# A change to a kernel

A Trainium2 kernel in Tile. Each change is traced through the code before it is run; then its result is given, and at the end why.

## The inputs

From the reference program:

~~~python
D_MODEL = 1024
BATCH = 1
SEQ = 256
DEPTH = 2
CHUNK = 64
WINDOW = 128
WIN_CHUNKS = WINDOW // CHUNK
BAND = (WIN_CHUNKS + 1) * CHUNK
HEAD_DIM = 64
ATTN_WIDTH = D_MODEL // 2
N_Q_HEADS = ATTN_WIDTH // HEAD_DIM
N_KV_HEADS = N_Q_HEADS // 4
KV_WIDTH = N_KV_HEADS * HEAD_DIM
LRU_WIDTH = D_MODEL
LRU_BLOCKS = 16
LRU_BLOCK = LRU_WIDTH // LRU_BLOCKS
CONV_WIDTH = 4
LRU_C = 8.0
N_MEM = 256
MEM_HEADS = 4
MEM_WIDTH = D_MODEL // 2
MEM_HEAD_DIM = MEM_WIDTH // MEM_HEADS
N_BRANCH = 3
D_FF = 11 * D_MODEL // 4
EPS = 1e-6
IN_WIDTH = ATTN_WIDTH + 2 * KV_WIDTH + 2 * LRU_WIDTH + MEM_WIDTH + N_BRANCH * D_MODEL
kernel_name = 'hybrid_swa_rglru_memory_macaron'
~~~

The reference program's inputs, by name, type and shape:

~~~text
x: float32 [1, 256, 1024]
mem: float32 [1, 256, 1024]
ffn1_norm: float32 [2, 1024]
ffn1_w_gate: float32 [2, 1024, 2816]
ffn1_w_up: float32 [2, 1024, 2816]
ffn1_w_down: float32 [2, 2816, 1024]
mix_norm: float32 [2, 1024]
w_in: float32 [2, 1024, 6400]
gate_bias: float32 [2, 3072]
attn_sinks: float32 [2, 8]
w_attn_out: float32 [2, 512, 1024]
conv_w: float32 [2, 4, 1024]
conv_b: float32 [2, 1024]
lru_wa: float32 [2, 16, 64, 64]
lru_ba: float32 [2, 1024]
lru_wx: float32 [2, 16, 64, 64]
lru_bx: float32 [2, 1024]
lru_lambda: float32 [2, 1024]
w_lru_out: float32 [2, 1024, 1024]
mem_norm: float32 [2, 1024]
w_mem_kv: float32 [2, 1024, 1024]
w_mem_out: float32 [2, 512, 1024]
w_out: float32 [2, 1024, 1024]
ffn2_norm: float32 [2, 1024]
ffn2_w_gate: float32 [2, 1024, 2816]
ffn2_w_up: float32 [2, 1024, 2816]
ffn2_w_down: float32 [2, 2816, 1024]
final_norm: float32 [1024]
~~~

## The kernel

This version passes the check below.

~~~python
import numpy as np
import concourse.bass as bass
import concourse.bacc as bacc
import concourse.tile as tile
from concourse import mybir
from concourse.bass_utils import run_bass_kernel_spmd
F32 = mybir.dt.float32
F32R = mybir.dt.float32r
I32 = mybir.dt.int32
AF = mybir.ActivationFunctionType
ALU = mybir.AluOpType
AX = mybir.AxisListType
D = 1024
S = 256
DEPTH = 2
KT = D // 128
D_FF = 2816
FT = D_FF // 128
N_MEM = 256
NQ = 8
HB = 8
EPS = 1e-6
BIG = 1e30
NBLK = 2 * 1728
NSLAB = NBLK // HB
WIN_SCALE = 0.125
MEM_SCALE = 128.0 ** -0.5
AHEAD = 3
LOAD_AHEAD = 5
C_Q, C_K, C_V, C_XR, C_YR, C_CQ, C_G = 0, 512, 640, 768, 1792, 2816, 3328
VEC8 = ("ffn1_norm", "mix_norm", "ffn2_norm", "mem_norm", "conv_b", "lru_ba", "lru_bx", "lru_lambda")
def vec_layout():
    off, n = {}, 0
    for l in range(DEPTH):
        for v in VEC8:
            off[v, l] = n
            n += 8
        off["gate_bias", l] = n
        n += 24
        off["conv_w", l] = n
        n += 32
        off["attn_sinks", l] = n
        n += 8
    off["final_norm", 0] = n
    n += 8
    return off, n
VOFF, NVEC = vec_layout()
def cols(c):
    return slice(c, c + 128)
class Halves:
    def __init__(self, t, nm, n=KT):
        self.slots = [t.big(nm, F32R, (128, 4, 2, 256)) for _ in range((n + 3) // 4)]
    def both(self, k):
        return self.slots[k // 4][:, k % 4, :, :].rearrange("p a n -> p (a n)")
    def hi(self, k, n=1):
        return self.part(k, n, 0)
    def lo(self, k, n=1):
        return self.part(k, n, 1)
    def part(self, k, n, i):
        s = self.slots[k // 4]
        return s[:, k % 4, i, :] if n == 1 else s[:, k % 4:k % 4 + n, i, :]
class Trunk:
    def __init__(self, tc, xT, memT, wpack, pk, const, outT):
        self.tc, self.nc = tc, tc.nc
        self.xT, self.memT, self.wpack, self.pkd, self.constd, self.outT = xT, memT, wpack, pk, const, outT
        self.order = []
        self.prepped = 0
        self.wtiles = {}
        self.dmaed = 0
        self.stages = {}
        self.now = 0
        self.tasks = []
        self.uid = 0
    def name(self, s):
        self.uid += 1
        return f"{s}_{self.uid}"
    def pools(self, ctx):
        tc = self.tc
        e = ctx.enter_context
        self.pc = e(tc.tile_pool(name="const", bufs=1))
        self.pbig = e(tc.tile_pool(name="big", bufs=14))
        self.ph4 = e(tc.tile_pool(name="h4", bufs=3))
        self.ps2 = e(tc.tile_pool(name="s2", bufs=4))
        self.ps1 = e(tc.tile_pool(name="s1", bufs=3))
        self.psm = e(tc.tile_pool(name="sm", bufs=2))
        self.pst = e(tc.tile_pool(name="stage", bufs=5))
        self.phl = e(tc.tile_pool(name="hl", bufs=5))
        self.pmm = e(tc.tile_pool(name="mm", bufs=3, space=bass.MemoryType.PSUM))
        self.patt = e(tc.tile_pool(name="att", bufs=2, space=bass.MemoryType.PSUM))
    def big(self, nm, dt=F32, shape=(128, 8, 256)):
        return self.pbig.tile(list(shape), dt, tag="big", name=self.name(nm))
    def h4(self, nm, dt=F32, shape=(128, 4, 256)):
        return self.ph4.tile(list(shape), dt, tag="h4", name=self.name(nm))
    def s2(self, nm, dt=F32, shape=(128, 2, 256)):
        return self.ps2.tile(list(shape), dt, tag="s2", name=self.name(nm))
    def s1(self, nm, dt=F32, shape=(128, 256)):
        return self.ps1.tile(list(shape), dt, tag="s1", name=self.name(nm))
    def sm(self, nm, shape=(128, 4)):
        return self.psm.tile(list(shape), F32, tag="sm_" + nm, name=self.name(nm))
    def mm(self, nm):
        return self.pmm.tile([128, 2, 2, 256], F32, tag="mm", name=self.name(nm))
    def att(self, nm):
        return self.patt.tile([128, 512], F32, tag="att", name=self.name(nm))
    def vec(self, v, l, i=None, n=8):
        o = VOFF[v, l]
        return self.pk[:, o:o + n] if i is None else self.pk[:, o + i:o + i + 1]
    def at(self, delay, fn, *a):
        self.uid += 1
        self.tasks.append((self.now + delay, self.uid, lambda: fn(*a)))
    def tick(self):
        self.now += 1
        while True:
            due = sorted(t for t in self.tasks if t[0] <= self.now)
            if not due:
                return
            self.tasks.remove(due[0])
            due[0][2]()
    def flush(self):
        self.now -= 1
        self.tick()
    def load(self, n=1):
        s = self.dmaed
        self.dmaed += 1
        st = self.pst.tile([128, HB * 128], F32, tag="stage", name=f"st_{s}")
        self.stages[s] = st
        for i in range(n):
            c = slice(i * HB * 128 // n, (i + 1) * HB * 128 // n)
            self.nc.sync.dma_start(st[:, c], self.wpack[s][:, c])
            yield
    def prep(self, n=1):
        nc = self.nc
        s = self.prepped
        self.prepped += 1
        while self.dmaed < min(s + LOAD_AHEAD, NSLAB):
            list(self.load())
        st = self.stages.pop(s)
        hi = self.phl.tile([128, HB * 128], F32R, tag="hi", name=f"whi_{s}")
        lo = self.phl.tile([128, HB * 128], F32R, tag="lo", name=f"wlo_{s}")
        self.wtiles[s] = (hi, lo)
        for i in range(n):
            c = slice(i * HB * 128 // n, (i + 1) * HB * 128 // n)
            nc.scalar.activation(hi[:, c], st[:, c], AF.Copy)
            nc.vector.tensor_tensor(lo[:, c], st[:, c], hi[:, c].bitcast(F32), op=ALU.subtract)
            yield
    def block(self, w, l, rows, cls, n=1):
        i = len(self.order)
        s, j = divmod(i, HB)
        if j == 0:
            while self.prepped <= min(s + AHEAD, NSLAB - 1):
                list(self.prep())
            self.tick()
        for m in range(n):
            self.order.append((w, l, rows, slice(cls.start + 128 * m, cls.start + 128 * m + 128) if n > 1 else cls))
        hi, lo = self.wtiles[s]
        c = slice(j * 128, (j + n) * 128)
        return hi[:, c], lo[:, c]
    def gemm(self, out, blocks, X, ks=None):
        n = len(blocks)
        both = out.rearrange("p a n -> p (a n)")
        for k in range(n) if ks is None else ks:
            hi, lo = self.block(*blocks[k])
            mm = self.nc.tensor.matmul
            mm(both, hi, X.both(k), start=(k == 0), stop=False)
            mm(out[:, 0, :], lo, X.hi(k), start=False, stop=(k == n - 1))
    def pair(self, nm, mk, X):
        ps = self.mm(nm)
        for m in range(2):
            self.gemm(ps[:, m, :, :], mk(m), X)
        return ps
    def singles(self, nm, mk, X):
        mm = self.nc.tensor.matmul
        for m in range(2):
            out = self.mm(nm)[:, 0, 0, :]
            blocks = mk(m)
            for k, b in enumerate(blocks):
                hi, lo = self.block(*b)
                mm(out, hi, X.hi(k), start=(k == 0), stop=False)
                mm(out, hi, X.lo(k), start=False, stop=False)
                mm(out, lo, X.hi(k), start=False, stop=(k == len(blocks) - 1))
            yield m, out
    def two_pairs(self, nm, mk0, mk1, X, start=False):
        ps = [self.mm(nm) for _ in range(2)]
        tiles = [(p[:, m, :, :], mk(m)) for p, mk in zip(ps, (mk0, mk1)) for m in range(2)]
        if start:
            for k in range(KT):
                for out, blocks in tiles:
                    self.gemm(out, blocks, X, [k])
            return ps
        for ks in (range(KT - 2), range(KT - 2, KT)):
            for out, blocks in tiles[:3]:
                self.gemm(out, blocks, X, ks)
        self.gemm(*tiles[3], X)
        return ps
    def join(self, dst, ps, then=None, late=False):
        self.nc.scalar.copy(dst, ps[:, :, 1, :])
        def add():
            self.nc.vector.tensor_tensor(dst, ps[:, :, 0, :], dst, op=ALU.add)
            if then:
                then()
        add() if late else self.at(1, add)
    def split(self, src, X, k, n, delay=None):
        hi = lambda: self.nc.scalar.activation(X.hi(k, n), src, AF.Copy)
        lo = lambda: self.nc.vector.tensor_tensor(X.lo(k, n), src, X.hi(k, n).bitcast(F32), op=ALU.subtract)
        if delay is None:
            hi()
            lo()
        else:
            self.at(delay, hi)
            self.at(delay + 1, lo)
    def rstd_a(self, parts, root=False):
        ps = self.att("stat")
        for t in range(2):
            for i, a in enumerate(parts):
                self.nc.tensor.matmul(ps[:, t:t + 1], a[:, 128 * t:128 * t + 128], self.ones[:, 0:1],
                                      start=(i == 0), stop=(i == len(parts) - 1))
        r, v, t = (self.sm(s, (128, 2)) for s in ("r", "v", "t"))
        V = self.nc.vector
        V.tensor_scalar(v, ps[:, 0:2], 1.0 / D, EPS, op0=ALU.mult, op1=ALU.add)
        if root:
            self.nc.scalar.activation(t, v, AF.Sqrt)
            V.reciprocal(r, t)
        else:
            V.tensor_scalar(t.bitcast(I32), v.bitcast(I32), 1, None, op0=ALU.logical_shift_right)
            V.tensor_scalar(r.bitcast(I32), t.bitcast(I32), -1, 0x5F3759DF, op0=ALU.mult, op1=ALU.add)
        for _ in range(1 if root else 3):
            V.tensor_tensor(t, r, r, op=ALU.mult)
            V.scalar_tensor_tensor(t, t, -0.5, v, op0=ALU.mult, op1=ALU.mult)
            V.scalar_tensor_tensor(r, t, 1.5, r, op0=ALU.add, op1=ALU.mult)
        return r
    def rstd_b(self, r, R=None):
        ps = self.att("rst")
        for t in range(2):
            self.nc.tensor.matmul(ps[:, 128 * t:128 * t + 128], r[:, t:t + 1].to_broadcast([128, 128]), self.ident,
                                  start=True, stop=True)
        if R is not None:
            self.nc.vector.tensor_copy(R, ps[:, 0:256])
        return ps[:, 0:256]
    class Norm:
        def __init__(self, t, vname, l, split=True):
            self.t, self.acc, self.R, self.v, self.l, self.waiting = t, None, None, vname, l, []
            self.xs, self.sq = None, []
            if split:
                self.xs = Halves(t, "xs")
        def hi_tiles(self, x, k0, n):
            for k in range(k0, k0 + n):
                self.t.nc.scalar.activation(self.xs.hi(k), x[:, k, :], AF.Copy, scale=self.t.vec(self.v, self.l, k))
        def lo_tiles(self, x, k0, n):
            for k in range(k0, k0 + n):
                self.t.nc.vector.scalar_tensor_tensor(
                    self.xs.lo(k), x[:, k, :], self.t.vec(self.v, self.l, k), self.xs.hi(k).bitcast(F32),
                    op0=ALU.mult, op1=ALU.subtract)
        def square(self, x, p):
            sq = self.t.s2("sq")
            self.sq.append(sq)
            self.t.nc.scalar.activation(sq, x[:, 2 * p:2 * p + 2, :], AF.Square)
        def add(self):
            t = self.t
            parts = [self.sq[0][:, m, :] for m in range(2)]
            self.sq.pop(0)
            if self.acc is None:
                self.acc = t.ps1.tile([128, 256], F32, tag="acc", name=t.name("acc"), bufs=1)
            else:
                parts = [self.acc] + parts
            a = parts[0]
            for b in parts[1:]:
                t.nc.vector.tensor_tensor(self.acc, a, b, op=ALU.add)
                a = self.acc
        def on_pair(self, x, p):
            t = self.t
            if self.xs is not None:
                t.at(1, self.hi_tiles, x, 2 * p, 2)
                t.at(1 if p == 2 else 2, self.lo_tiles, x, 2 * p, 2)
            t.at(1, self.square, x, p)
            t.at(3, self.add)
        def on_last(self, x, k):
            self.hi_tiles(x, k, 1)
            self.lo_tiles(x, k, 1)
            if k == KT - 1:
                self.t.at(1, self.square, x, 3)
                self.t.at(2, self.add)
        def then(self, a, b):
            self.t.at(a, self.a)
            self.t.at(b, self.b)
        def a(self):
            self.r = self.t.rstd_a([self.acc])
        def b(self):
            self.R = self.t.ps1.tile([128, 256], F32, tag="R", name=self.t.name("R"), bufs=2)
            self.t.rstd_b(self.r, self.R)
            self.R2 = self.R.unsqueeze(1).to_broadcast([128, 2, 256])
            for f in self.waiting:
                f()
        def when(self, f):
            if self.R is None:
                self.waiting.append(f)
            else:
                f()
    def start(self):
        nc = self.nc
        warm = self.sm("warm")
        nc.gpsimd.memset(warm, 1.0)
        nc.scalar.activation(warm, warm, AF.Silu)
        zero = self.s1("zero")
        nc.vector.memset(zero, 0.0)
        ps = self.att("warm")
        for _ in range(9):
            nc.tensor.matmul(ps[:, 0:128], zero[:, 0:128], zero[:, 128:256], start=True, stop=True)
        self.pk = self.pc.tile([128, NVEC], F32, name="pk")
        g = self.pk[:, 0:8]
        self.x = self.big("x")
        n0 = self.Norm(self, "ffn1_norm", 0)
        self.cst = self.pc.tile([128, 640], F32, name="cst")
        self.ones, self.ident, self.dist = self.cst[:, 0:128], self.cst[:, 128:256], self.cst[:, 256:640]
        ld = lambda p: nc.sync.dma_start(self.x[:, 2 * p:2 * p + 2, :], self.xT[:, 2 * p:2 * p + 2, :])
        ld(0)
        nc.scalar.dma_start(g, self.pkd[:, 0:8])
        for p in range(4):
            list(self.load(2))
            if p < 3:
                ld(p + 1)
        list(self.load())
        nc.sync.dma_start(self.cst, self.constd)
        nc.sync.dma_start(self.pk[:, 8:], self.pkd[:, 8:])
        for p in range(4):
            for k in (2 * p, 2 * p + 1):
                if k % 2:
                    nc.vector.tensor_scalar(n0.xs.hi(k), self.x[:, k, :], g[:, k:k + 1], None, op0=ALU.mult)
                else:
                    nc.scalar.activation(n0.xs.hi(k), self.x[:, k, :], AF.Copy, scale=g[:, k:k + 1])
            n0.lo_tiles(self.x, 2 * p, 2)
            list(self.prep(4 if p == 0 else 2))
        for p in range(4):
            self.at(1, n0.square, self.x, p)
            self.at(1 + p // 2, n0.add)
        n0.then(6, 8)
        return n0
    def lru_consts(self):
        nc, V = self.nc, self.nc.vector
        lc = self.pc.tile([128, 10, 8 * DEPTH], F32, name="lc")
        col = iter(range(10))
        t = lambda nm: lc[:, next(col), :]
        y, ab, z, s, s2, w, acc = (t(f"lc{i}") for i in range(7))
        self.cv, self.cvn, self.cv2 = t("cv"), t("cvn"), t("cv2")
        for l in range(DEPTH):
            V.tensor_scalar(y[:, 8 * l:8 * l + 8], self.vec("lru_lambda", l), -1.0, None, op0=ALU.mult)
        N = 9
        def step1():
            V.scalar_tensor_tensor(ab, y, -1.0, y, op0=ALU.mult, op1=ALU.max)
            nc.scalar.activation(z, ab, AF.Exp, scale=-1.0)
        def step2():
            V.tensor_scalar(s, z, 2.0, None, op0=ALU.add)
            V.reciprocal(w, s)
            V.tensor_tensor(s, z, w, op=ALU.mult)
            V.tensor_tensor(s2, s, s, op=ALU.mult)
            V.tensor_scalar(acc, s2, 1.0 / (2 * N + 1), 1.0 / (2 * N - 1), op0=ALU.mult, op1=ALU.add)
        def series(ks):
            for k in ks:
                V.tensor_tensor(acc, acc, s2, op=ALU.mult)
                V.tensor_scalar(acc, acc, 1.0 / (2 * k + 1), None, op0=ALU.add)
        def step3():
            V.tensor_tensor(acc, acc, s, op=ALU.mult)
            V.tensor_scalar(y, y, 0.0, None, op0=ALU.max)
            V.scalar_tensor_tensor(acc, acc, 2.0, y, op0=ALU.mult, op1=ALU.add)
            V.tensor_scalar(self.cv, acc, -8.0, None, op0=ALU.mult)
            V.tensor_scalar(self.cvn, acc, 8.0, None, op0=ALU.mult)
            V.tensor_scalar(self.cv2, acc, -16.0, None, op0=ALU.mult)
        step1()
        self.at(1, step2)
        self.at(3, series, range(N - 2, N - 5, -1))
        self.at(5, series, range(N - 5, N - 8, -1))
        self.at(7, series, range(N - 8, -1, -1))
        self.at(9, step3)
    def load_mem(self):
        self.mem = self.big("mem")
        self.nc.sync.dma_start(self.mem, self.memT)
    def mem_norm(self):
        n = self.Norm(self, "mem_norm", 0, split=False)
        self.load_mem()
        for p in range(4):
            self.at(5 + p, n.square, self.mem, p)
            self.at(6 + p, n.add)
        def b():
            self.Rm = self.pc.tile([128, 256], F32, name="Rm")
            self.rstd_b(n.r, self.Rm)
        self.at(11, n.a)
        self.at(14, b)
    def mem_split(self, l):
        m = self.mem
        n = self.Norm(self, "mem_norm", l)
        for p in range(4):
            mp = m[:, 2 * p:2 * p + 2, :]
            R2 = self.Rm.unsqueeze(1).to_broadcast([128, 2, 256])
            self.at(2 * p, lambda mp=mp: self.nc.vector.tensor_tensor(mp, mp, R2, op=ALU.mult))
            self.at(2 * p + 3, n.hi_tiles, m, 2 * p, 2)
            self.at(2 * p + 4, n.lo_tiles, m, 2 * p, 2)
        self.mn = n.xs
    def ffn(self, l, w, norm, nxt, last=False):
        nc, V = self.nc, self.nc.vector
        h = Halves(self, "h", FT)
        kb = lambda nm, fp: (lambda m: [(f"{w}_{nm}", l, cols(128 * k), cols(128 * (2 * fp + m))) for k in range(KT)])
        def gate(pg):
            g = self.s2("g")
            def rest():
                V.tensor_tensor(g, g, norm.R2, op=ALU.mult)
                self.at(1, lambda: nc.scalar.activation(g, g, AF.Silu))
            self.join(g, pg, lambda: norm.when(rest))
            return g
        def up(pu, g, fp):
            u = self.s2("u")
            if fp == FT // 2 - 1:
                self.join(u, pu, late=True)
                V.tensor_tensor(u, u, g, op=ALU.mult)
                self.at(1, self.split, u, h, 2 * fp, 2)
                return
            def rest():
                self.at(2, lambda: V.tensor_tensor(u, u, g, op=ALU.mult))
                self.split(u, h, 2 * fp, 2, delay=3)
            self.join(u, pu, lambda: norm.when(rest))
        for fp in range(FT // 2):
            if fp == 0:
                pg, pu = self.two_pairs("pgu", kb("w_gate", fp), kb("w_up", fp), norm.xs, start=not self.order)
                g = gate(pg)
            else:
                g = gate(self.pair("pg", kb("w_gate", fp), norm.xs))
                pu = self.pair("pu", kb("w_up", fp), norm.xs)
            up(pu, g, fp)
        n = self.Norm(self, *nxt)
        down = lambda mp: (lambda m: [(f"{w}_w_down", l, cols(128 * f), cols(128 * (2 * mp + m))) for f in range(FT)])
        if last:
            return self.finish(n, norm, down, h)
        for mp in range(4):
            self.half_step(mp, self.pair("pd", down(mp), h), norm, n)
        return n
    def half_step(self, p, ps, norm, n, then=None):
        V = self.nc.vector
        xp = self.x[:, 2 * p:2 * p + 2, :]
        d = self.s2("d")
        self.nc.scalar.copy(d, ps[:, :, 1, :])
        def add():
            V.tensor_tensor(d, ps[:, :, 0, :], d, op=ALU.add)
            V.scalar_tensor_tensor(d, d, 0.5, norm.R2, op0=ALU.mult, op1=ALU.mult)
            if p == 3:
                for m in range(2):
                    V.tensor_tensor(xp[:, m, :], xp[:, m, :], d[:, m, :], op=ALU.add)
                    n.on_last(self.x, 6 + m)
                return
            V.tensor_tensor(xp, xp, d, op=ALU.add)
            n.on_pair(self.x, p)
            if then:
                then(p)
        if p == 3:
            add()
        else:
            self.at(1, add)
    def half_single(self, k, ps, norm):
        V = self.nc.vector
        d = self.s1("d")
        V.scalar_tensor_tensor(d, ps, 0.5, norm.R, op0=ALU.mult, op1=ALU.mult)
        V.tensor_tensor(self.x[:, k, :], self.x[:, k, :], d, op=ALU.add)
    def finish(self, n, norm, down, h):
        nc, V, A, G = self.nc, self.nc.vector, self.nc.scalar, self.nc.gpsimd
        x = self.x
        g = lambda k: self.vec("final_norm", 0, k)
        xg = self.big("xg")
        def gain(p):
            for k in (2 * p, 2 * p + 1):
                A.activation(xg[:, k, :], x[:, k, :], AF.Copy, scale=g(k))
        for mp in range(3):
            self.half_step(mp, self.pair("pd", down(mp), h), norm, n, lambda p: self.at(1, gain, p))
        warm = self.sm("warm")
        A.activation(warm, self.ident[:, 0:4], AF.Sqrt)
        sq = self.s2("sq")
        for m, ps in self.singles("pd", down(3), h):
            xk = x[:, 6 + m, :]
            self.half_single(6 + m, ps, norm)
            V.tensor_tensor(sq[:, m, :], xk, xk, op=ALU.mult)
            if m == 0:
                V.tensor_tensor(n.acc, n.acc, sq[:, 0, :], op=ALU.add)
            A.activation(xg[:, 6 + m, :], xk, AF.Copy, scale=g(6 + m))
        while self.tasks:
            self.tick()
        R = self.rstd_b(self.rstd_a([n.acc, sq[:, 1, :]], root=True)).unsqueeze(1).to_broadcast([128, 2, 256])
        for p in range(4):
            xp = xg[:, 2 * p:2 * p + 2, :]
            V.tensor_tensor(xp, xp, R, op=ALU.mult)
            (nc.sync, nc.scalar)[p % 2].dma_start(self.outT[:, 2 * p:2 * p + 2, :], xp)
    def mem_kv(self, l):
        nc = self.nc
        assert len(self.order) % 4 == 0
        self.mkv = self.big("mkv")
        kT = self.mkv[:, 0:4, :]
        v = self.mkv[:, 4:8, :].rearrange("p (t a) n -> p t (a n)", t=2)
        for p in range(2):
            ps = self.pair("mk", lambda m: [("w_mem_kv", l, cols(128 * k), cols(128 * (2 * p + m)))
                                            for k in range(KT)], self.mn)
            self.join(kT[:, 2 * p:2 * p + 2, :], ps)
        ps = self.mm("mv").rearrange("p t a n -> p t (a n)")
        for k in range(KT):
            hi, lo = self.block("w_mem_kv", l, cols(128 * k), cols(512), n=4)
            for t in range(2):
                xh, xl = (a[:, 128 * t:128 * t + 128] for a in (self.mn.hi(k), self.mn.lo(k)))
                nc.tensor.matmul(ps[:, t, :], xh, hi, start=(k == 0), stop=False)
                nc.tensor.matmul(ps[:, t, :], xh, lo, start=False, stop=False)
                nc.tensor.matmul(ps[:, t, :], xl, hi, start=False, stop=(k == KT - 1))
        for t in range(2):
            nc.scalar.copy(v[:, t, :], ps[:, t, :])
        self.mk, self.mv = kT, v
    def mix(self, l, norm, nxt):
        nc, V, A, G = self.nc, self.nc.vector, self.nc.scalar, self.nc.gpsimd
        w = lambda base, p: (lambda m: [("w_in", l, cols(128 * k), cols(base + 128 * (2 * p + m))) for k in range(KT)])
        sl = lambda p: slice(2 * p, 2 * p + 2)
        xr, xc = self.big("xr"), self.big("xc")
        xcs = Halves(self, "xcs")
        def project(dst, ps):
            mult = lambda: V.tensor_tensor(dst, dst, norm.R2, op=ALU.mult)
            self.join(dst, ps, lambda: norm.when(mult))
        def conv(p, ps):
            project(xr[:, sl(p), :], ps)
            xq = slice(2 * p, 2 * p + 2)
            tap = lambda c, i: self.vec("conv_w", l, 8 * i + c)
            def first():
                for c in (2 * p, 2 * p + 1):
                    A.activation(xc[:, c, :], xr[:, c, :], AF.Identity, scale=tap(c, 3), bias=self.vec("conv_b", l, c))
            def others(c):
                for d in (1, 2, 3):
                    V.scalar_tensor_tensor(xc[:, c, d:], xr[:, c, :256 - d], tap(c, 3 - d), xc[:, c, d:],
                                           op0=ALU.mult, op1=ALU.add)
            self.at(3, first)
            self.at(4, others, 2 * p)
            self.at(5, others, 2 * p + 1)
            self.split(xc[:, xq, :], xcs, 2 * p, 2, delay=6)
        for p in range(4):
            conv(p, self.pair("pxr", w(C_XR, p), norm.xs))
        gi, r = self.big("gi"), self.big("r")
        def lru_gates(p):
            ps = self.mm("lg")
            for i, nm in enumerate(("lru_wa", "lru_wx")):
                for m in range(2):
                    c = 2 * p + m
                    hi, lo = self.block(nm, l, None, ("bd", c))
                    mm = nc.tensor.matmul
                    mm(ps[:, i, m, :], hi, xcs.hi(c), start=True, stop=False)
                    mm(ps[:, i, m, :], hi, xcs.lo(c), start=False, stop=False)
                    mm(ps[:, i, m, :], lo, xcs.hi(c), start=False, stop=True)
            for m in range(2):
                c = 2 * p + m
                A.activation(r[:, c, :], ps[:, 0, m, :], AF.Sigmoid, bias=self.vec("lru_ba", l, c))
                A.activation(gi[:, c, :], ps[:, 1, m, :], AF.Sigmoid, bias=self.vec("lru_bx", l, c))
            V.tensor_tensor(gi[:, sl(p), :], gi[:, sl(p), :], xc[:, sl(p), :], op=ALU.mult)
        kv = self.ps2.tile([128, 2, 256], F32, tag="kv", name=self.name("kv"), bufs=1)
        ps = self.pair("pkv", w(C_K, 0), norm.xs)
        project(kv, ps)
        vt = self.ps1.tile([128, 2, 128], F32, tag="vt", name=self.name("vt"), bufs=1)
        def v_transpose():
            ps = self.att("pvt")
            for t in range(2):
                nc.tensor.transpose(ps[:, 128 * t:128 * t + 128], kv[:, 1, 128 * t:128 * t + 128], self.ident)
            A.copy(vt.rearrange("p a n -> p (a n)"), ps[:, 0:256])
        self.at(4, v_transpose)
        qcq = self.big("qcq")
        for p in range(4):
            if p < 2:
                ps = self.pair("pq", lambda m: [("w_in", l, cols(128 * k), ("q", 2 * p + m)) for k in range(KT)], norm.xs)
            else:
                ps = self.pair("pcq", w(C_CQ, p - 2), norm.xs)
            project(qcq[:, sl(p), :], ps)
            lru_gates(p)
        a, ms = self.big("a"), self.big("ms")
        def decay(c):
            cv = lambda t: t[:, 8 * l + c:8 * l + c + 1]
            e2, nth = self.s1("e2"), self.s1("nth")
            A.activation(e2, r[:, c, :], AF.Exp, scale=cv(self.cv2))
            A.activation(nth, r[:, c, :], AF.Tanh, scale=cv(self.cvn))
            A.activation(a[:, c, :], r[:, c, :], AF.Exp, scale=cv(self.cv))
            V.scalar_tensor_tensor(ms[:, c, :], e2, 1.0, nth, op0=ALU.add, op1=ALU.mult)
            if c % 4 == 3:
                V.tensor_scalar(ms[:, c - 3:c + 1, :], ms[:, c - 3:c + 1, :], 0.0, None, op0=ALU.max)
        out = {}
        self.attention_tasks(l, kv, vt, qcq, out)
        for c in range(KT):
            self.at(1 + c, decay, c)
        T_LRU = 21
        yr = self.big("yr")
        hv = lambda q: slice(4 * q, 4 * q + 4)
        def root(q):
            h = hv(q)
            A.activation(ms[:, h, :], ms[:, h, :], AF.Sqrt)
        def drive(q):
            h = hv(q)
            V.memset(ms[:, h, 0:1], 1.0)
            V.tensor_tensor(ms[:, h, :], ms[:, h, :], gi[:, h, :], op=ALU.mult)
        def scan(c):
            V.tensor_tensor_scan(gi[:, c, :], a[:, c, :], ms[:, c, :], 0.0, op0=ALU.mult, op1=ALU.add)
        def gelu(q):
            A.activation(yr[:, hv(q), :], yr[:, hv(q), :], AF.Gelu_apprx_tanh)
        def gated(q):
            h = hv(q)
            if q == 0:
                out["R"] = Halves(self, "R")
            V.tensor_tensor(yr[:, h, :], yr[:, h, :], gi[:, h, :], op=ALU.mult)
            self.split(yr[:, h, :], out["R"], 4 * q, 4, delay=1)
        t0 = T_LRU
        for q in range(2):
            self.at(t0 + q, root, q)
            self.at(t0 + 2 + q, gelu, q)
            self.at(t0 + 2 + 4 * q, drive, q)
            for i in range(4):
                self.at(t0 + 3 + 4 * q + i // 2, scan, 4 * q + i)
            self.at(t0 + 5 + 4 * q, gated, q)
        for p in range(4):
            ps = self.pair("pyr", w(C_YR, p), norm.xs)
            project(yr[:, sl(p), :], ps)
        gates = []
        def sig(g, p):
            for c in (2 * p, 2 * p + 1):
                A.activation(gates[g][:, c, :], gates[g][:, c, :], AF.Sigmoid, bias=self.vec("gate_bias", l, 8 * g + c))
        for i in range(12):
            if i < 8:
                self.at(t0 + 4 + i, sig, i // 4, i % 4)
        for g in range(3):
            gt = self.big(f"g{g}")
            gates.append(gt)
            for p in range(4):
                ps = self.pair("pgt", w(C_G + 1024 * g, p), norm.xs)
                project(gt[:, sl(p), :], ps)
                if g == 2:
                    self.at(3, sig, g, p)
        xm = Halves(self, "m")
        while any(k not in out for k in "ACR"):
            self.tick()
        for p in range(4):
            acc = None
            for nm, gt, X, n in (("w_attn_out", gates[0], out["A"], 4), ("w_mem_out", gates[2], out["C"], 4),
                                 ("w_lru_out", gates[1], out["R"], KT)):
                rows = (lambda k: ("q", k)) if nm == "w_attn_out" else (lambda k: cols(128 * k))
                mk = lambda m: [(nm, l, rows(k), cols(128 * (2 * p + m))) for k in range(n)]
                t = self.s2("gated")
                if p == 3 and gt is gates[1]:
                    ps = self.pair("pbr", mk, X)
                    A.copy(t, ps[:, :, 1, :])
                    for m in range(2):
                        tm = t[:, m, :]
                        V.tensor_tensor(tm, ps[:, m, 0, :], tm, op=ALU.add)
                        V.tensor_tensor(tm, tm, gt[:, 6 + m, :], op=ALU.mult)
                        V.tensor_tensor(tm, tm, acc[:, m, :], op=ALU.add)
                        self.split(tm, xm, 6 + m, 1)
                    continue
                def gated(t=t, gt=gt, acc=acc, p=p):
                    V.tensor_tensor(t, t, gt[:, sl(p), :], op=ALU.mult)
                    if acc is not None:
                        V.tensor_tensor(t, t, acc, op=ALU.add)
                self.join(t, self.pair("pbr", mk, X), gated)
                acc = t
            if p < 3:
                self.split(acc, xm, 2 * p, 2, delay=2)
        n = self.Norm(self, *nxt)
        wo = lambda p: (lambda m: [("w_out", l, cols(128 * k), cols(128 * (2 * p + m))) for k in range(KT)])
        def add(p, ps):
            xp = self.x[:, sl(p), :]
            if p == 3:
                for m in range(2):
                    for i in range(2):
                        V.tensor_tensor(xp[:, m, :], ps[:, m, i, :], xp[:, m, :], op=ALU.add)
                    n.on_last(self.x, 6 + m)
                return
            for i in range(2):
                V.tensor_tensor(xp, ps[:, :, i, :], xp, op=ALU.add)
            n.on_pair(self.x, p)
        for p, ps in enumerate(self.two_pairs("pwo", wo(0), wo(1), xm)):
            add(p, ps)
        for p in (2, 3):
            add(p, self.pair("pwo", wo(p), xm))
        return n
    def attention_tasks(self, l, kv, vt, qcq, out):
        nc, V, A, T, G = self.nc, self.nc.vector, self.nc.scalar, self.nc.tensor, self.nc.gpsimd
        k = kv[:, 0, :]
        sinks = self.vec("attn_sinks", l)
        st = {}
        def win_scores(qt, g, js):
            n = 128 * (qt + 1)
            qs = slice(128 * qt, 128 * qt + 128)
            gp = slice(64 * g, 64 * g + 64)
            P = self.h4("P") if js[0] == 0 else st["w", qt, g]
            st["w", qt, g] = P
            d = self.dist[:, 0:128] if qt == 0 else self.dist[:, 128:384]
            ps = self.att("ws").rearrange("p (a n) -> p a n", n=n)
            for j in js:
                T.matmul(ps[:, j - js[0], :], qcq[gp, j, qs], k[gp, 0:n], start=True, stop=True)
            for j in js:
                V.scalar_tensor_tensor(P[:, j, 0:n], d, -8.0 * 2.0 ** -(4 * g + j + 1), ps[:, j - js[0], :],
                                       op0=ALU.mult, op1=ALU.add)
        def win_max(qt, g):
            n = 128 * (qt + 1)
            P = st["w", qt, g]
            mx, ng, es, den = (self.sm(s) for s in ("mx", "ng", "es", "den"))
            sk = sinks[:, 4 * g:4 * g + 4]
            V.tensor_reduce(mx, P[:, :, 0:n], axis=AX.X, op=ALU.max)
            V.scalar_tensor_tensor(mx, mx, WIN_SCALE, sk, op0=ALU.mult, op1=ALU.max)
            V.tensor_scalar(ng, mx, -1.0, None, op0=ALU.mult)
            V.tensor_tensor(es, sk, mx, op=ALU.subtract)
            st["w", qt, g] = (P, ng, es, den)
        def win_exp(qt, g):
            n = 128 * (qt + 1)
            P, ng, es, den = st["w", qt, g]
            for j in range(4):
                A.activation(P[:, j, 0:n], P[:, j, 0:n], AF.Exp, scale=WIN_SCALE, bias=ng[:, j:j + 1],
                             accum_out=den[:, j:j + 1])
            A.activation(es, es, AF.Exp)
        def normalise(P, den):
            V.reciprocal(den, den)
            V.tensor_tensor(P, P, den.unsqueeze(2).to_broadcast([128, 4, P.shape[2]]), op=ALU.mult)
        def win_norm(qt, g):
            P, ng, es, den = st["w", qt, g]
            V.tensor_tensor(den, den, es, op=ALU.add)
            normalise(P[:, :, 0:128 * (qt + 1)], den)
            st["w", qt, g] = P
        def win_transpose(qt, g):
            P = st.pop(("w", qt, g))
            if "P0" not in st:
                st["P0"] = self.big("PT0", F32, (128, 2, 4, 256))
                st["P1"] = self.h4("PT1", F32, (128, 2, 4, 128))
            for t in range(qt + 1):
                ps = self.att("wt").rearrange("p (a n) -> p a n", n=128)
                for j in range(4):
                    T.transpose(ps[:, j, :], P[:, j, 128 * t:128 * t + 128], self.ident)
                A.copy(st["P0"][:, g, :, 128 * qt:128 * qt + 128] if t == 0 else st["P1"][:, g, :, :], ps)
        def win_values():
            out["A"] = Halves(self, "A", 4)
            ps = self.mm("wv").rearrange("p a b n -> p (a b) n")
            for j in range(4):
                for t in range(2):
                    for g in range(2):
                        gp = slice(64 * g, 64 * g + 64)
                        if t == 0:
                            T.matmul(ps[gp, j, :], vt[:, 0, gp], st["P0"][:, g, j, :], start=True, stop=False)
                        else:
                            T.matmul(ps[gp, j, 128:256], vt[:, 1, gp], st["P1"][:, g, j, :], start=False, stop=True)
            self.split(ps, out["A"], 0, 4, delay=0)
        def mem_scores(qt):
            qs = slice(128 * qt, 128 * qt + 128)
            ng, den = self.sm("ng"), self.sm("den")
            tiles = []
            for i in range(2):
                ps = self.att("ms").rearrange("p (a n) -> p a n", n=256)
                tiles.append(ps)
                for h in range(2):
                    T.matmul(ps[:, h, :], qcq[:, 4 + 2 * i + h, qs], self.mk[:, 2 * i + h, :], start=True, stop=True)
                V.tensor_reduce(ng[:, 2 * i:2 * i + 2], ps, axis=AX.X, op=ALU.max)
            V.tensor_scalar(ng, ng, -MEM_SCALE, None, op0=ALU.mult)
            st["m", qt] = (tiles, ng, den)
        def mem_exp(qt):
            tiles, ng, den = st["m", qt]
            P = self.h4("P")
            for h in range(4):
                A.activation(P[:, h, :], tiles[h // 2][:, h % 2, :], AF.Exp, scale=MEM_SCALE, bias=ng[:, h:h + 1],
                             accum_out=den[:, h:h + 1])
            st["m", qt] = (P, den)
        def mem_norm(qt):
            P, den = st["m", qt]
            normalise(P, den)
            st["m", qt] = P
        def mem_transpose(qt):
            P = st.pop(("m", qt))
            if "M" not in st:
                st["M"] = self.big("MT", F32, (128, 4, 2, 256))
            for t in range(2):
                ps = self.att("mt").rearrange("p (a n) -> p a n", n=128)
                for h in range(4):
                    T.transpose(ps[:, h, :], P[:, h, 128 * t:128 * t + 128], self.ident)
                A.copy(st["M"][:, :, t, 128 * qt:128 * qt + 128], ps)
        def mem_values():
            out["C"] = Halves(self, "C", 4)
            ps = self.mm("mv").rearrange("p a b n -> p (a b) n")
            for h in range(4):
                for t in range(2):
                    T.matmul(ps[:, h, :], self.mv[:, t, 128 * h:128 * h + 128], st["M"][:, h, t, :],
                             start=(t == 0), stop=(t == 1))
            self.split(ps, out["C"], 0, 4, delay=0)
        for (qt, g), ts in (((0, 0), (1, 3, 4, 7)), ((0, 1), (3, 5, 6, 9)), ((1, 0), (10, 12, 13, 15)),
                            ((1, 1), (13, 15, 16, 18))):
            for i in range(qt + 1):
                self.at(ts[0] + i, win_scores, qt, g, range(2 * i, 2 * i + 2) if qt else range(4))
            self.at(ts[0] + qt, win_max, qt, g)
            for t, f in zip(ts[1:], (win_exp, win_norm, win_transpose)):
                self.at(t, f, qt, g)
        for qt, ts in enumerate(((16, 17, 19, 22), (19, 20, 22, 24))):
            for t, f in zip(ts, (mem_scores, mem_exp, mem_norm, mem_transpose)):
                self.at(t, f, qt)
        self.at(20, win_values)
        self.at(26, mem_values)
    def run(self):
        nc = self.nc
        n = self.start()
        for l in range(DEPTH):
            if l == 0:
                self.at(10, self.mem_norm)
                self.at(26, self.mem_split, 0)
                self.at(32, self.lru_consts)
            else:
                self.at(10, self.load_mem)
                self.at(14, self.mem_split, 1)
            n = self.ffn(l, "ffn1", n, ("mix_norm", l))
            n.then(5, 7)
            self.mem_kv(l)
            n = self.mix(l, n, ("ffn2_norm", l))
            n.then(5, 7)
            last = l + 1 == DEPTH
            n = self.ffn(l, "ffn2", n, ("final_norm", 0, False) if last else ("ffn1_norm", l + 1), last)
            if not last:
                n.then(5, 7)
        assert len(self.order) == NBLK
QROWS = [np.r_[64 * j:64 * j + 64, 256 + 64 * j:256 + 64 * j + 64] for j in range(4)]
def pack_weights(order, inp):
    out = np.zeros((NSLAB, 128, HB, 128), np.float32)
    for i, (w, l, rows, cls) in enumerate(order):
        dst = out[i // HB, :, i % HB, :]
        if rows is None:
            c = cls[1]
            dst[0:64, 0:64] = inp[w][l, 2 * c]
            dst[64:128, 64:128] = inp[w][l, 2 * c + 1]
            continue
        if isinstance(rows, tuple):
            rows = QROWS[rows[1]]
        if isinstance(cls, tuple):
            cls = QROWS[cls[1]]
        dst[...] = inp[w][l][rows, cls]
    return out.reshape(NSLAB, 128, HB * 128)
def pack_vectors(inp):
    pk = np.zeros((128, NVEC), np.float32)
    for (v, l), o in VOFF.items():
        if v == "final_norm":
            a = inp[v].reshape(8, 128).T
        elif v == "attn_sinks":
            a = np.broadcast_to(inp[v][l], (128, 8))
        else:
            a = inp[v][l].reshape(-1, 128).T
        pk[:, o:o + a.shape[1]] = a
    return pk
def constants():
    i = np.arange(256)
    dist = np.abs(i[:, None] - i[None, :]).astype(np.float32)
    qc, kc = i[:, None] // 64, i[None, :] // 64
    dist[(kc > qc) | (kc < qc - 2)] = BIG
    return np.concatenate([np.ones((128, 128)), np.eye(128), dist[:128, :128], dist[128:, :]], axis=1).astype(np.float32)
def feature_major(a):
    return np.ascontiguousarray(a.reshape(S, KT, 128).transpose(2, 1, 0))
def kernel(**inputs):
    from contextlib import ExitStack
    inp = {k: np.asarray(v) for k, v in inputs.items()}
    nc = bacc.Bacc("TRN2", target_bir_lowering=False, num_devices=1)
    d_in = lambda nm, shape: nc.dram_tensor(nm, shape, F32, kind="ExternalInput").ap()
    xT, memT = d_in("xT", (128, KT, S)), d_in("memT", (128, KT, N_MEM))
    wpack = d_in("wpack", (NSLAB, 128, HB * 128))
    pk, cst = d_in("pk", (128, NVEC)), d_in("cst", (128, 640))
    outT = nc.dram_tensor("outT", (128, KT, S), F32, kind="ExternalOutput").ap()
    with tile.TileContext(nc) as tc:
        with ExitStack() as ctx:
            t = Trunk(tc, xT, memT, wpack, pk, cst, outT)
            t.pools(ctx)
            ctx.enter_context(tc.manual_schedule())
            t.run()
    arrays = {
        "xT": feature_major(inp["x"][0]),
        "memT": feature_major(inp["mem"][0]),
        "wpack": pack_weights(t.order, inp),
        "pk": pack_vectors(inp),
        "cst": constants(),
    }
    r = run_bass_kernel_spmd(nc, [arrays], core_ids=[0])
    o = np.asarray(r.results[0]["outT"])
    return np.ascontiguousarray(o.transpose(2, 1, 0).reshape(1, S, D))
~~~

## The check

Each version is built for the chip and then run in the instruction-level simulator with its race detector on. The run must end, and the outputs must be finite and agree with the reference within bounds. A version can fail by a data race, a semaphore race, a deadlock, NaN or inf, wrong values, a read of memory that it has not written, or a refusal by the build. The simulator fills memory that was never written with NaN and refuses most reads of bytes that still belong to an earlier tile. Tile gives a tile its slot at its first write; tiles of one tag take their slots in the order in which the code first writes them, while other ready work may be reordered; a deadlock over slots is found when the kernel is built.

## Change 1, to the kernel above

~~~diff
--- before.py
+++ after.py
@@ -310,28 +310,34 @@
         n0 = self.Norm(self, "ffn1_norm", 0)
         self.cst = self.pc.tile([128, 640], F32, name="cst")
         self.ones, self.ident, self.dist = self.cst[:, 0:128], self.cst[:, 128:256], self.cst[:, 256:640]
-        ld = lambda p: nc.sync.dma_start(self.x[:, 2 * p:2 * p + 2, :], self.xT[:, 2 * p:2 * p + 2, :])
-        ld(0)
+        ld = lambda e, a, b: e.dma_start(self.x[:, a:b, :], self.xT[:, a:b, :])
+        ld(nc.sync, 0, 1)
         nc.scalar.dma_start(g, self.pkd[:, 0:8])
-        for p in range(4):
+        ld(nc.scalar, 1, 2)
+        list(self.load(4))
+        for p in range(1, 4):
+            ld(nc.sync, 2 * p, 2 * p + 2)
             list(self.load(2))
-            if p < 3:
-                ld(p + 1)
         list(self.load())
         nc.sync.dma_start(self.cst, self.constd)
         nc.sync.dma_start(self.pk[:, 8:], self.pkd[:, 8:])
-        for p in range(4):
-            for k in (2 * p, 2 * p + 1):
-                if k % 2:
-                    nc.vector.tensor_scalar(n0.xs.hi(k), self.x[:, k, :], g[:, k:k + 1], None, op0=ALU.mult)
-                else:
-                    nc.scalar.activation(n0.xs.hi(k), self.x[:, k, :], AF.Copy, scale=g[:, k:k + 1])
-            n0.lo_tiles(self.x, 2 * p, 2)
-            list(self.prep(4 if p == 0 else 2))
+        for k in range(KT):
+            if k == 0 or k % 4 == 3:
+                nc.vector.tensor_scalar(n0.xs.hi(k), self.x[:, k, :], g[:, k:k + 1], None, op0=ALU.mult)
+            else:
+                nc.scalar.activation(n0.xs.hi(k), self.x[:, k, :], AF.Copy, scale=g[:, k:k + 1])
+            if k % 2 == 0:
+                parts = self.prep(4 if k == 0 else 2)
+            if k == 1:
+                next(parts)
+            n0.lo_tiles(self.x, k, 1)
+            for _ in range(2 if k == 0 else 1):
+                next(parts)
+        list(parts)
         for p in range(4):
             self.at(1, n0.square, self.x, p)
             self.at(1 + p // 2, n0.add)
-        n0.then(6, 8)
+        n0.then(6, 9)
         return n0
     def lru_consts(self):
         nc, V = self.nc, self.nc.vector
@@ -381,8 +387,8 @@
         def b():
             self.Rm = self.pc.tile([128, 256], F32, name="Rm")
             self.rstd_b(n.r, self.Rm)
-        self.at(11, n.a)
-        self.at(14, b)
+        self.at(12, n.a)
+        self.at(15, b)
     def mem_split(self, l):
         m = self.mem
         n = self.Norm(self, "mem_norm", l)
@@ -524,10 +530,11 @@
                 for d in (1, 2, 3):
                     V.scalar_tensor_tensor(xc[:, c, d:], xr[:, c, :256 - d], tap(c, 3 - d), xc[:, c, d:],
                                            op0=ALU.mult, op1=ALU.add)
-            self.at(3, first)
-            self.at(4, others, 2 * p)
-            self.at(5, others, 2 * p + 1)
-            self.split(xc[:, xq, :], xcs, 2 * p, 2, delay=6)
+            late = (0, 0, 1, 2)[p]
+            self.at(3 + late, first)
+            self.at(4 + late, others, 2 * p)
+            self.at(5 + late, others, 2 * p + 1)
+            self.split(xc[:, xq, :], xcs, 2 * p, 2, delay=6 + late)
         for p in range(4):
             conv(p, self.pair("pxr", w(C_XR, p), norm.xs))
         gi, r = self.big("gi"), self.big("r")
~~~

### Trace

**Step 1. The hunks.**
- `start`, loads: `x` slice 0 goes on the sync queue and slice 1 on the scalar queue. Slab 0 loads in four pieces, slabs 1 to 3 in two. Tags `big` and `stage`.
- `start`, split: hi/lo of `x` per k, with `prep` driven by `next`. Tags `big`, `stage`, `hi`, `lo`.
- `start`, `n0.then(6, 9)`: `b` of the first norm moves from tick 8 to 9. It touches `R`, an `att` bank, and everything in `waiting`, hence tag `s2`.
- `mem_norm`: `n.a` 11 to 12, `b` 14 to 15; `Rm`, `att`, `sm_*`.
- `conv`: `late` = 0, 0, 1, 2 added to the delays; `xc`, `xcs`.

**Step 2. Is all of `x` still loaded?** `ld(nc.sync, 0, 1)`, `ld(nc.scalar, 1, 2)`, then `2p..2p+2` for p = 1, 2, 3 give slices 0 to 7, each once. `g` is loaded on the scalar queue as before. `load(4)` uses pieces of 256 columns, the same cut as `prep(4)`. Loads count 1+3+1 = 5 slabs, for `bufs=5`. Closed by the slice list.

**Step 3. Does the generator do all its pieces?** For k=0, `prep(4)` is made and stepped twice. At k=1 it is stepped once before `lo_tiles` and once after, so four pieces. For k=2 a new `prep(2)` is stepped once, and at k=3 once more: both pieces. The same holds for k=4,5 and 6,7. The body up to each `yield` has written its piece, so an unexhausted generator leaves nothing undone. `prepped` rises at the first `next`, so slabs come as 0, 1, 2, 3. On slab 1's first step, `dmaed`=5 < 6 loads slab 5 into slab 0's slot, whose readers were all issued by k=1.

The hi writers are Vector for k=0,3,7 and Scalar for 1,2,4,5,6. Each k has one writer, placed before `lo_tiles(self.x, k, 1)`. `tensor_scalar` and `activation` already wrote F32R tiles with these operands, all in SBUF.

**Step 4. What does `b` at tick 9 hold back?** One tick falls at each slab's first block. With `start` true, `two_pairs` issues 32 blocks: ticks 1 to 4. After it, `gate` writes g0 and `up` writes u0 (now=4). The fp=1 gate pair takes ticks 5, 6, then g1 is written. Its up pair takes 7, 8, then u1. The fp=2 gate pair takes 9, 10, then g2 is written by `self.nc.scalar.copy(dst, ps[:, :, 1, :])` at now=10.

All five are tag `s2`, in a pool with `bufs=4`. The `sq` tiles are finished by tick 2. So g0, u0, g1, u1 fill the four slots, and g2 needs one of them back.

**Step 5. When is the first of the four released?**
- Before the change: `b` at 8 runs `waiting`. u0's `rest` sets `self.at(2, lambda: V.tensor_tensor(u, u, g, op=ALU.mult))` for tick 10. That is g0's last reader, and tick 10 precedes the g2 copy. It fits exactly.
- After: `b` at 9. g0's Silu goes to 10, the u0·g0 multiply to 11, u0's split to 12 and 13. g1's `rest` also runs at 9, but its last reader is u1's multiply. u1's add is at 9, so that multiply is at 11 and u1's split at 12, 13.

Last uses are therefore g0 at 11, g1 at 11, u0 at 13, u1 at 13. At now=10 no slot has had its last reader issued, yet g2's first write is issued there.

**Step 6. Can the wait resolve by itself on another engine?** The g2 copy is on ScalarE, and g0's last reader on VectorE, so a plain cross-engine wait might still pass. Next in program order is fp=2's up pair. Its first block is slab 10, with `while self.prepped <= min(s + AHEAD, NSLAB - 1)`, which preps slab 13 before `self.tick()`. That issues `nc.scalar.activation(hi[:, c], ...)` behind the g2 copy on ScalarE, then on VectorE the `lo` subtraction that reads this hi. Only then does tick 11 issue the multiply, behind that subtraction.

The PSUM page of the Trainium skill calls the ScalarE and VectorE queues strict FIFO. In code order the circle is: g2 copy waits for g0's slot; that waits for the multiply; it stands behind lo of slab 13; lo waits for hi of slab 13; hi stands behind the g2 copy. It closes.

**Step 7. Could the scheduler reorder out of it?** The multiply's own data are ready: the Silu at tick 10 precedes the copy. A free scheduler could place it first. The kernel, however, enters `tc.manual_schedule()`, whose name suggests that code order is kept; its body is not printed. The rest of `s2` can be counted as a comparison: in steady state g lives five ticks and u five on a period of four. With the memory squares at ticks 15 to 18, the count reaches four (u2, g3, sq1, u3 at 16; g3, u3, sq3, g4 at 18) but never five. That count fits a kernel whose slots are met in code order.

**Step 8. `mem_norm`.** Called at tick 10, `n.a` lands at 22 and `b` at 25. The last `add` is at 19. `mem_split` is at 26, and `Rm` is written at 25 before it. No gap here.

**Step 9. `conv`.** With T the tick after the fourth pair, p=3 splits at T+8 and T+9, and p=2 at T+5 and T+6. `lru_gates(2)` comes after pkv, three query pairs and two half-slab gates, about T+9; `lru_gates(3)` about T+11. Each split is issued before its read. The `others` taps follow `first` by a tick as before.

**Step 10. Weighing.** The data movement and split hunks hold. The finding is `n0.then(6, 9)`: five `s2` tiles would be needed with four slots, and the release sits behind work that waits for the blocked copy. With code order kept, this is met on every schedule, while the build hands out slots. The residual doubt is whether the scheduler may move the multiply ahead. The forecast is a deadlock over the `s2` slots.

Verdict before the run: it deadlocks (chance of passing: 17 in 100).

### Result

The version deadlocked.

~~~text
DeadlockException: Deadlock detected!
Tile g_69_463 (needed by I-464, InstTensorCopy from kernel.py::195) is waiting for a slot of tag 's2' of pool 's2' (bufs=4); all of that tag's slots are held by g_33_287, g_42_356, u_35_289, u_45_404.
Tile st_18_492 (needed by I-493, InstDMACopy from kernel.py::128) is waiting for a slot of tag 'stage' of pool 'stage' (bufs=5); all of that tag's slots are held by st_13_359, st_14_382, st_15_407, st_16_437, st_17_466.
If the tiles on a line above must be live at the same time, raise bufs= for their tag or give some of them another tag.
  line 862, in kernel: with tile.TileContext(nc) as tc:
~~~

## Trying a fix

Step 5 found it: g_69 is g2, and the four s2 holders are g0, u0, g1, u1. st_18 waits on stage tiles behind that blocked copy. Issuing the multiply one tick after `rest` frees g0 at tick 10 and keeps `n0.then(6, 9)`.

~~~diff
--- before.py
+++ after.py
@@ -419,5 +419,5 @@
                 return
             def rest():
-                self.at(2, lambda: V.tensor_tensor(u, u, g, op=ALU.mult))
+                self.at(1, lambda: V.tensor_tensor(u, u, g, op=ALU.mult))
                 self.split(u, h, 2 * fp, 2, delay=3)
             self.join(u, pu, lambda: norm.when(rest))
~~~

At tick 10 the Silu, queued with the lower uid, precedes the multiply, and both precede the g2 copy; g1 is released there too. The same line serves every ffn: there Silu still comes first, g tiles only end sooner, and splits stay later. Recounting ticks 15 to 18 with the memory squares gives at most four s2 tiles. No space is added; a later fault hidden in the conv delays is the residual risk. Chance of passing: 88 in 100.

The patched version passed the check.

The run confirms that the earlier multiply cures the fault while `n0.then(6, 9)` stays; the patched version was not run on a chip. The patch gives up one tick of distance between the Silu and the multiply in every gate and up pair except the last of each `ffn`. The message also names a larger `bufs=` for the tag, which was not tried. The count for ticks 15 to 18 and the conv delays were not tested alone.

## Why change 1 failed

The rule, from the code and the message: with `bufs=4` and all four slots held, the last use of at least one holder must not stand behind work that waits for the fifth tile's first write. With code order kept, issuing that use ahead of the write is one safe order. Before the change, `b` at tick 8 kept that order with no whole tick to spare.

On a chip. The build stops while the instructions are being ordered, so no program exists and nothing reaches a chip.

The trace in hindsight. The forecast was right, by the real cause. Steps 4 and 5 decided it: they list the four holders and the waiting tile that the message names.

Step 7 rested on a guess: `tc.manual_schedule()` is not printed, and the trace read from its name that code order is kept. The result supports that reading as far as this case goes, since the scheduler did not move the multiply ahead. Step 6's circle is likely: the held stage tiles fit it, though the message names no engine order.

The pass of the patched version agrees with steps 2, 3, 8 and 9, whose hunks it keeps, but tests none of them alone.

To carry over. When a change delays a task that releases waiting work, list the tiles of each tag that it keeps live; where they fill every slot, check that the last reader of at least one is issued before the next tile's first write, or at least does not stand behind work that waits for that write.
